# A change to a kernel

A Trainium2 kernel in raw Bass. Each change is traced through the code before it is run; then its result is given, and at the end why.

## The inputs

From the reference program:

~~~python
D_MODEL = 1024
BATCH = 1
SEQ = 512
DEPTH = 1
MLSTM_HEADS = 4
MLSTM_HEAD_DIM = D_MODEL // 8
MLSTM_WIDTH = MLSTM_HEADS * MLSTM_HEAD_DIM
HGRN_HEADS = 4
HGRN_HEAD_DIM = D_MODEL // 8
HGRN_WIDTH = HGRN_HEADS * HGRN_HEAD_DIM
MIX_WIDTH = MLSTM_WIDTH + HGRN_WIDTH
CONV_WIDTH = 4
MLSTM_CHUNK = 64
HGRN_CHUNK = 16
D_FF = ((8 * D_MODEL // 3 + 255) // 256) * 256
FFN_RESIDUAL_WEIGHT = 0.5
EPS = 1e-6
N_MOD = 9
M_NEG = -1e30
PROJ_SPLITS = [MLSTM_WIDTH, MLSTM_WIDTH, MLSTM_WIDTH, MLSTM_WIDTH, 2 * MLSTM_HEADS,
               HGRN_WIDTH, HGRN_WIDTH, HGRN_WIDTH, HGRN_WIDTH]
PROJ_WIDTH = sum(PROJ_SPLITS)
PROJ_IDX = list(np.cumsum(PROJ_SPLITS)[:-1])
DEPTH_2 = 2
N_MIXERS = 2
D_FF_2 = 4 * D_MODEL
NORM_EPS = 1e-6
GLA_HEADS = 4
GLA_DK = D_MODEL // 2 // GLA_HEADS
GLA_DV = D_MODEL // GLA_HEADS
GLA_GATE_RANK = 16
GLA_TAU = 16.0
GLA_CHUNK = 64
GLA_IN = 2 * GLA_HEADS * GLA_DK + 2 * D_MODEL + GLA_GATE_RANK
DIFF_HEADS = 8
DIFF_DV = 2 * DIFF_DH
Q_BLOCK = 128
def setup_inputs(seed=0):
    out = dict(first_inputs(seed))
    for name, value in second_inputs(seed + 1).items():
        if name != "x":
            out[name + "_2"] = value
    return out
def setup_inputs(seed=0):
    import zlib
    import numpy as np
    out = dict(_drawn_inputs(seed))
    spreads = {}
    factors = {'ffn1_pre_g': 4.922,
     'ffn1_post_g': 6.568,
     'mix_pre_g': 2.886,
     'mix_post_g': 3.35,
     'mlstm_conv_b': 64.0,
     'mlstm_norm_g': 20.392,
     'hgrn_lb_logits': 2.69,
     'hgrn_norm_g': 4.793,
     'ffn2_pre_g': 5.425,
     'ffn2_post_g': 7.495,
     'gla_b_a_2': 4.99,
     'gla_b_r_2': 8.0,
     'gla_norm_g_2': 5.782,
     'diff_lambda_2': 2.817,
     'diff_subln_g_2': 6.263}
    for name, (base, spread) in spreads.items():
        noise = np.random.default_rng([zlib.crc32(name.encode()), seed]).standard_normal(out[name].shape)
        drawn = base * np.exp(spread * noise) if base else spread * noise
        out[name] = __import__('jax').numpy.asarray(drawn.astype(out[name].dtype))
    for name, factor in factors.items():
        out[name] = (out[name] * factor).astype(out[name].dtype)
    return out
~~~

## The kernel

This version passes the check below. Parts that the changes do not touch are left out, as marked.

~~~python
import math
from collections import deque
from contextlib import ExitStack
import numpy as np
import concourse.bass as bass
from concourse import mybir
S = 512
D = 1024
NT = D // 128
EPS = 1e-6
NRAW = 6
NW = 4
# ... lines 13 to 35 left out
MIX_ORDER = [("hq", 0, 4), ("mif", 0, 1), ("hf", 0, 4)]
# ... lines 37 to 39 left out
MIX_ORDER += [("mv", 0, 4), ("mo", 0, 4), ("wout", 0, 8)]
# ... lines 41 to 45 left out
    at, out = 0, {}
# ... lines 47 to 76 left out
        self.make, self.sem, self.count, self.at, self.emptied = make, {}, {}, {}, {}
# ... lines 78 to 80 left out
    def up(self, kind, *key, bank=None):
        if kind not in self.sem:
            self.sem[kind] = self.make("s_" + kind)
        n = self.count[kind] = self.count.get(kind, 0) + 1
        if self.rehearsal:
            assert (kind, key) not in self.at, (kind, key)
            self.at[kind, key] = n
            if bank is not None:
                self.emptied[bank] = (kind, key)
        assert self.at[kind, key] == n, (kind, key)
        return self.sem[kind], 1
    def on(self, kind, *key):
        if self.rehearsal:
            return None, 1
        return self.sem[kind], self.at[kind, key]
# ... lines 96 to 100 left out
        self.turn, self.before = deque(range(len(self.tiles))), {}
# ... lines 102 to 105 left out
        before, self.before[b], self.of[key] = self.before.get(b), key, b
# ... lines 107 to 109 left out
    def at(self, *key):
        return self.tiles[self.of.get(key, 0)]
# ... lines 112 to 116 left out
        self.engine, self.seen = engine, {}
    def wait_ge(self, sem, value):
        if sem is None:
            return
        if self.seen.get(sem.name, 0) < value:
            self.seen[sem.name] = value
            self.engine.wait_ge(sem, value)
# ... lines 124 to 140 left out
def plan(k, dram):
    lin, ada, marks = [], {}, {}
# ... lines 143 to 146 left out
    def add(name, tag, width=1024):
        add_units(name, tag, 0, dram[name].shape[0], width)
    for b, n in (("ffn1", 3), ("mix", 0), ("ffn2", 3)):
        if b == "mix":
            for part in MIX_ORDER:
                add_units("w_" + part[0], part[0], part[1], part[2], 256 if part[0] == "mif" else 1024)
            continue
# ... lines 154 to 158 left out
    for layer in range(2):
        if layer == 0:
            for part in ("gq", "ga", "gk", "gv", "gr", "go"):
# ... lines 162 to 183 left out
    k.lin, k.stream = lin, stream
    k.home, k.before, at = [], [], 0
    holds = {}
    for u, (name, i, tag, width) in enumerate(lin):
        halves = (0,) if tag in ("do0", "do1") else (0, 1)
        at += at % 2 * (len(halves) - 1)
        k.home.append((at // 2 % NW, 512 * (at % 2)))
        spots = [(at + i) % (2 * NW) for i in halves]
# ... lines 192 to 203 left out
        self.k, self.e, self.w, self.sig, self.u, self.ahead = k, e, Once(e), k.sig, 0, deque()
# ... lines 205 to 208 left out
class Pe(Engine):
    def bank(self, *key, hold=False):
        tile, before = self.k.banks.take(key, hold)
# ... lines 212 to 215 left out
        w, sig, e, k = self.w, self.sig, self.e, self.k
        xh, xl, lo, st = x
# ... lines 218 to 227 left out
        slot, at = k.home[u]
# ... lines 229 to 248 left out
        w, sig = self.w, self.sig
        us = [self.count(tag) for _ in range(many)]
# ... lines 251 to 262 left out
    def first_units(self, tags, x, hi, before):
        w, sig, e, k = self.w, self.sig, self.e, self.k
        xh, xl, lo, st = x
        us = [self.count(tag) for tag in tags]
# ... lines 267 to 273 left out
        def low(kt, u, t):
            key = (*st, kt) if t else (*st, kt, 0)
            w.wait_ge(*sig.on(lo, *key))
            mm = e.matmul(half_of(outs[u], t), k.whi[:, k.home[u][0], 128 * kt:128 * kt + 128], half_of(xl[:, kt, :], t),
                          start=False, stop=kt == NT - 1)
            if t and kt == NT - 1:
                mm.then_inc(*sig.up("lin", u))
        for t in range(2):
            for kt in range(NT):
# ... lines 283 to 288 left out
                for u in us[0:2] if kt else ():
                    low(kt - 1, u, t)
            for u in us[0:2]:
                low(NT - 1, u, t)
            if t == 0:
                outs[us[2]] = self.bank("u", us[2])
            for kt in range(NT):
                high(kt, us[2], t)
                low(kt, us[2], t)
    def half_totals(self, st, t):
        k, w, sig = self.k, self.w, self.sig
# ... lines 300 to 314 left out
        w, sig, e, k = self.w, self.sig, self.e, self.k
        xh, xl, lo, st = x
        us = [self.count(tag) for tag in tags]
# ... lines 318 to 342 left out
        w, sig, e, k = self.w, self.sig, self.e, self.k
        xh, xl, lo, st = x
# ... lines 345 to 360 left out
    def four(self, tags, x, hi, early, lag, between=None):
        w, sig, e, k = self.w, self.sig, self.e, self.k
        xh, xl, lo, st = x
        us = [self.count(tag) for tag in tags]
        outs = [self.bank("u", u) for u in us]
        def high(kt, group):
            w.wait_ge(*sig.on(hi, *st, kt))
            c = slice(128 * kt, 128 * kt + 128)
            for u in group:
                w.wait_ge(*sig.on("wlo", u))
                out = outs[u - us[0]]
                e.matmul(out, k.whi[:, k.home[u][0], c], xh[:, kt, :], start=kt == 0, stop=False)
                e.matmul(out, k.wlo[:, k.home[u][0], c], xh[:, kt, :], start=False, stop=False)
        def low(kt, u):
            w.wait_ge(*sig.on(lo, *st, kt))
            mm = e.matmul(outs[u - us[0]], k.whi[:, k.home[u][0], 128 * kt:128 * kt + 128], xl[:, kt, :], start=False,
                          stop=kt == NT - 1)
            if kt == NT - 1:
                mm.then_inc(*sig.up("lin", u))
        groups = (us[0:early], us[early:])
        for n in range(NT + lag):
            for kt, group in zip((n, n - lag), groups):
                if between and group == groups[1]:
                    between(n)
                if not 0 <= kt < NT:
                    continue
                high(kt, group)
                for u in group:
                    for at in range(max(kt - 1, 0), kt if kt < NT - 1 else NT):
                        low(at, u)
# ... lines 391 to 400 left out
        w, sig, k = self.w, self.sig, self.k
# ... lines 402 to 411 left out
        out, before = self.k.banks.next()
# ... lines 413 to 433 left out
    def turned_rows(self, key, tile, sel, bank, hold=False):
# ... lines 435 to 444 left out
    def bridge(self, st):
        w, sig, k = self.w, self.sig, self.k
        out, hz, cz = self.bank("S", st), self.bank("hz", st), self.bank("cz", st)
# ... lines 448 to 450 left out
        self.wide_column(hz, k.tm(0), True, False)
        w.wait_ge(*sig.on("sq", st, 7))
        self.wide_column(out, k.tm(5), False, True).then_inc(*sig.up("tot", st))
        w.wait_ge(*sig.on("hz", st, 7))
        self.wide_column(hz, k.tm(1), False, True).then_inc(*sig.up("tot", "hz", st))
        w.wait_ge(*sig.on("czsum", st))
        self.wide_column(cz, k.tm(6), True, True).then_inc(*sig.up("tot", "cz", st))
        self.root(st, 0)
# ... lines 459 to 468 left out
    def root(self, st, warm=2):
        if warm:
            self.warm(warm)
        self.w.wait_ge(*self.sig.on("rrow", st))
        self.spread(("R", st), self.k.rs, 0)
        if warm:
            self.warm(warm)
    def ffn(self, st, counts, gated):
        k = self.k
        y = (k.yhi, k.ylo, "ylo", (st,))
        def up(g):
            tag, n = f"{st}_up{g}", counts[g] * (2 if gated else 1)
            done = 0
            if g == 0:
                done = 4 if gated else 3
                if not gated:
                    self.first_units([tag] * 3, y, "yhi", {"mlp0": "gla", "mlp1": "diff"}[st])
                elif st == "ffn1":
                    self.four([tag] * 4, y, "yhi", 2, 3, self.shift_ahead)
# ... lines 488 to 494 stand in the diff
            a = (k.ahi[st][g % 2], k.alo[st][g % 2], "alo", (st, g))
            last = not gated and g == len(counts) - 1
            for n in range(NT - HALVED[st] if last else NT):
# ... lines 498 to 505 left out
        if gated:
# ... lines 507 to 510 left out
    def decay(self, st, q, kk, bg):
        w, sig, e, k = self.w, self.sig, self.e, self.k
# ... lines 513 to 518 left out
        for h in range(4):
            w.wait_ge(*(sig.on("qin", st, h) if st == "mix" else sig.on("qdec", st, h, -1)))
# ... lines 521 to 523 left out
        for n, hh in enumerate(k.levels[st]):
            for h in range(4):
# ... lines 526 to 528 left out
                if hh <= 64:
                    scores(h, n)
                    continue
# ... lines 532 to 541 left out
        w, sig, e, k = self.w, self.sig, self.e, self.k
# ... lines 543 to 546 left out
        at = 0
# ... lines 548 to 551 left out
                wd = 384 - 128 * j
                e.matmul(out[:, 128 * (j + 1):512], v, atto[:, h, at:at + wd], start=False, stop=False)
                at += wd
        mm.then_inc(*sig.up("mixv", st, i))
# ... lines 556 to 562 stand in the diff
        w.wait_ge(*sig.on("gquad"))
        e.matmul(out[0:8, :], k.cst[:, QUAD_C:QUAD_C + 8], k.tm(3)[:, 0:S], start=True, stop=True).then_inc(
            *sig.up("gsel", "sum"))
        for _ in range(3):
# ... lines 567 to 591 left out
        self.decay("mix", k.hq, k.hk, bg)
# ... lines 593 to 596 left out
        for h in range(4):
            self.mix_values("mix", h, h, k.vals, 128 * h)
# ... lines 599 to 662 left out
        x = (k.yhi, k.ylo, "ylo", ("mixx",))
        order = [4, 5, 6, 7, 0, 1, 2, 3]
        self.pair(["wout", "wout"], x, "yhi", order, lambda kt: mlstm_spreads() if kt == 0 else None)
        for _ in range(6):
            self.linear("wout", x, order)
        self.bridge("mix")
# ... lines 669 to 675 stand in the diff
            out = self.bank("gz", i)
            w.wait_ge(k.s_a2, 16)
            w.wait_ge(*sig.on("galr"))
            e.matmul(out, k.tm(0)[:, 128 * i:128 * i + 128], k.tm(1)[:, 0:S], start=True,
# ... lines 680 to 690 left out
        self.decay("gla", k.gq, k.gk, bg)
# ... lines 692 to 718 left out
        x = (k.yhi, k.ylo, "ylo", ("glax",))
        self.pair(["go", "go"], x, "yhi", hook=second)
        for _ in range(6 - HALVED["gla"]):
            self.linear("go", x)
        self.last_units("gla", "go", lambda kt: (k.yhi[:, kt, :], k.ylo[:, kt, :]), ("ylo", "glax"), HALVED["gla"])
    def diff(self):
        w, sig, e, k = self.w, self.sig, self.e, self.k
        y = (k.yhi, k.ylo, "ylo", ("diff",))
        self.first_units(["dqkv"] * 3, y, "yhi", "mlp0")
# ... lines 728 to 829 left out
    def program(self):
# ... lines 831 to 835 left out
        self.root("start", 0)
# ... lines 837 to 839 left out
        self.mix()
# ... lines 841 to 847 left out
class Act(Engine):
# ... lines 849 to 851 left out
    def prep_to(self, u):
        k, w = self.k, self.w
        while self.ready <= min(u, len(k.lin) - 1):
            n = self.ready
            if k.lin[n][2] in QUADRANTS:
                self.ready += 1
                continue
            width = k.lin[n][3]
            slot, times = k.slot("lin", n)
            w.wait_ge(k.s_raw[slot], 16 * times)
            for old in k.before[n]:
                w.wait_ge(*self.sig.on("lin", old))
            home, at = k.home[n]
            self.e.activation(k.whi[:, home, at:at + width], k.raw[:, slot, 0:width],
                              k.ACT.Copy).then_inc(*self.sig.up("whi", n))
            self.ready += 1
    def unit(self, tag):
        u = self.ahead.popleft() if self.ahead else self.count(tag)
        self.prep_to(u + NW - 1)
        return u
    def four(self, tags):
        self.ahead.extend([self.count(tag) for tag in tags])
        self.prep_to(self.ahead[0] + NW)
    def pair(self, tags, hook=None):
        us = [self.count(tag) for tag in tags]
        self.prep_to(us[0] + NW - 1)
        if hook:
            hook()
        self.prep_to(us[0] + NW)
        return us
    def tokens(self, tag, kind, first, dst):
        us = [self.count(tag) for _ in range(4)]
        self.prep_to(us[0] + NW + 1)
# ... lines 885 to 888 left out
        self.prep_to(us[0] + NW + 2)
# ... lines 890 to 898 left out
    def last_units(self, st, g, tag, nx=None, v_shift=None):
        k, w, sig, e = self.k, self.w, self.sig, self.e
        first = NT - HALVED[st]
        us = [self.count(tag) for _ in range(first, NT)]
        self.prep_to(us[-1])
# ... lines 904 to 907 left out
        def root(t):
            c = slice(2 * t, 2 * t + 2)
            w.wait_ge(*sig.on("tot", st, t))
            e.activation(k.rs[:, c], k.banks.at("S", st)[:, c], k.ACT.Sqrt, bias=k.eps, scale=1.0 / D).then_inc(
                *sig.up("rsq", st, t, bank=("S", st) if t else None))
        def high(n, t):
            w.wait_ge(*sig.on("scaled", nx, n, t))
            w.wait_ge(*sig.on("mod", v_shift))
            e.activation(half_of(k.yhi[:, n, :], t), half_of(k.tm(n)[:, 0:S], t), k.ACT.Identity,
                         bias=k.mod[:, 8 * v_shift + n:8 * v_shift + n + 1]).then_inc(
                *sig.up("yhi", nx, n, *(() if t else (0,))))
        self.ready_root()
        if nx:
            self.prep_to(us[-1] + 1)
        for n in range(first, NT):
            squared(n, 0)
        root(0)
        if nx is None:
            for n in range(first, NT):
                squared(n, 1)
            root(1)
            return
        squared(5, 1)
        self.prep_to(us[-1] + 2)
# ... lines 932 to 934 left out
        self.prep_to(us[-1] + 3)
# ... lines 936 to 940 left out
        root(1)
        high(7, 0)
        self.prep_to(us[-1] + 4)
        for n in range(NT):
            high(n, 1)
    def bridge_square(self, st, n, z):
        k, w, sig = self.k, self.w, self.sig
        if n == 7:
            self.ready_root()
        if n >= 2:
            w.wait_ge(*sig.on("sqadd", st, n - 1))
            w.wait_ge(*sig.on("czadd", st, n - 1))
        self.square("sq", (st, n), k.tm(4 if n == 0 else 5)[:, 0:S], z)
        w.wait_ge(*sig.on("coef", st + "z"))
        self.e.activation(k.tm(6 if n == 0 else 7)[:, 0:S], z, k.ACT.Square, scale=k.coef[:, 8 + n:9 + n]).then_inc(
            *sig.up("cz", st, n))
    def root(self, st):
        k = self.k
        self.w.wait_ge(*self.sig.on("tot", st))
        self.w.wait_ge(k.s_cst, 16)
        sums = k.banks.at("S", st)[:, 0:4] if st == "start" else k.banks.at("S", st)[:, 0:S:128]
        self.e.activation(k.rs[:, 0:4], sums, k.ACT.Sqrt, bias=k.eps,
                          scale=1.0 / D).then_inc(*self.sig.up("rsq", st, bank=("S", st) if st != "start" else None))
# ... lines 964 to 971 left out
    def prenorm(self, st, sums, v_shift):
        k, w, sig = self.k, self.w, self.sig
# ... lines 974 to 977 left out
        self.root(sums[:-1])
        self.prep_to(self.u + NW - 1)
# ... lines 980 to 982 left out
        for n in range(NT):
            w.wait_ge(*sig.on("scaled", st, n))
            w.wait_ge(*sig.on("mod", v_shift))
            self.e.activation(k.yhi[:, n, :], k.tm(n)[:, 0:S], k.ACT.Identity,
                              bias=k.mod[:, 8 * v_shift + n:8 * v_shift + n + 1]).then_inc(*sig.up("yhi", st, n))
# ... lines 988 to 992 left out
    def first_norm(self):
        k, w, sig = self.k, self.w, self.sig
        self.root("start")
        for n in range(NT):
            self.prep_to((0, 1, 1, 2, 3, 3, 3, 3)[n])
            w.wait_ge(*sig.on("scaled", "ffn1", n))
            w.wait_ge(*sig.on("mod0", n))
            self.e.activation(k.yhi[:, n, :], k.tm(n)[:, 0:S], k.ACT.Identity,
                              bias=k.mod[:, n:n + 1]).then_inc(*sig.up("yhi", "ffn1", n))
    def ffn(self, st, counts, gated):
        k, w, sig, e = self.k, self.w, self.sig, self.e
        fn = k.ACT.Silu if gated else k.ACT.Relu
        before = []
        def up(g):
            for i in range(counts[g]):
                tag, first = f"{st}_up{g}", (g, i) == (0, 0)
                if first:
                    self.four([tag] * 4)
                u = self.unit(tag)
                buf = k.tm(len(before) % 4)[:, 0:S]
                w.wait_ge(*sig.on("lin", u))
                if len(before) >= 4:
                    w.wait_ge(*sig.on("alo", *before[-4]))
                before.append((st, g, i))
                e.activation(buf, k.banks.at("u", u), fn).then_inc(*sig.up("hid", st, g, i, bank=("u", u)))
                if gated:
                    self.unit(tag)
                w.wait_ge(*sig.on("hid2", st, g, i))
                if g >= 2 and i == 0:
                    w.wait_ge(*sig.on("lin", k.last[f"{st}_dn{g - 2}"]))
                e.activation(k.ahi[st][g % 2][:, i, :], buf, k.ACT.Copy).then_inc(*sig.up("ahi", st, g, i))
        def down(g):
            for n in range(NT - HALVED[st] if not gated and g == 3 else NT):
                u = self.unit(f"{st}_dn{g}")
                if gated and g == 0:
                    w.wait_ge(*sig.on("lin", u))
                    e.activation(k.yac[st][:, n, :], k.banks.at("u", u), k.ACT.Copy).then_inc(
# ... lines 1030 to 1036 stand in the diff
                    else:
                        self.square_end(st, n)
        up(0)
        for g in range(1, len(counts)):
# ... lines 1041 to 1043 left out
    def to_y(self, st, n, src, *ready):
        self.w.wait_ge(*self.sig.on(*ready))
        hi, _ = self.k.x_in(st, n)
        self.e.activation(hi, d4(src) if len(hi.shape) == 3 else src, self.k.ACT.Copy).then_inc(
            *self.sig.up("yhi", st, n))
    def decay(self, st, bg):
        k, w, sig, e = self.k, self.w, self.sig, self.e
        bg()
        for n, hh in enumerate(k.levels[st]):
            for h in range(4):
                if hh < 128:
                    continue
# ... lines 1056 to 1065 left out
    def mix(self):
        k, w, sig, e, F = self.k, self.w, self.sig, self.e, self.k.ACT
# ... lines 1068 to 1070 left out
        self.four(["hq"] * 4)
        w.wait_ge(*sig.on("ada", 8, 7))
        e.dma_start(k.crow[:, :], k.dram["c_2"]).then_inc(k.s_c, 16)
        for i in range(4):
            u = self.unit("hq")
# ... lines 1076 to 1079 left out
            e.activation(k.hq[:, i, :], k.banks.at("u", u), F.Silu).then_inc(*sig.up("qin", "mix", i, bank=("u", u)))
# ... lines 1081 to 1129 left out
        self.decay("mix", bg)
        while todo:
            bg()
        for h in range(4):
            w.wait_ge(*sig.on("mixv", "mix", h))
            e.activation(k.hq[:, h, :], k.banks.at("mv", "mix", h), F.Copy).then_inc(
                *sig.up("ho", "h", h, bank=("mv", "mix", h)))
            w.wait_ge(*sig.on("ho", "h", h))
            self.square("hsq", ("h", h), k.tm(4 + h)[:, 0:S], k.hq[:, h, :])
# ... lines 1139 to 1152 left out
        def gate(unit=self.unit):
# ... lines 1154 to 1183 left out
        for h in range(4):
            if h == 2:
                gate(self.count)
            self.to_y("mixx", 4 + h, k.hq[:, h, :], "hn", "h", h)
# ... lines 1188 to 1191 left out
                self.to_y("mixx", h, k.mo[:, h, :], "hn", "m", h)
        us = self.pair(["wout", "wout"], mlstm_normed)
        for n in range(NT):
# ... lines 1195 to 1204 stand in the diff
        for i in range(4):
            u = self.unit("gq")
            w.wait_ge(*sig.on("lin", u))
            e.activation(k.gq[:, i, :], k.banks.at("u", u), F.Copy, scale=128.0 ** -0.5).then_inc(
# ... lines 1209 to 1269 left out
        us = self.pair(["go", "go"], lambda: heads_normed(4, 8))
# ... lines 1271 to 1275 left out
    def diff(self):
        k, w, sig, e, F = self.k, self.w, self.sig, self.e, self.k.ACT
        self.four(["dqkv"] * 4)
# ... lines 1279 to 1324 left out
        for s in range(34):
# ... lines 1326 to 1350 left out
            if s == 33:
                self.prep_to(k.first["do"])
# ... lines 1353 to 1365 left out
        for n in range(NT - HALVED["diff"]):
            self.count("do1")
            w.wait_ge(*sig.on("acc", "diff", 1, n))
            if n in (0, 3):
                self.prep_to(k.first["do"] + (1 if n == 0 else 2))
            self.square_end("diff", n)
    def program(self):
        k, w, sig, e = self.k, self.w, self.sig, self.e
# ... lines 1374 to 1388 left out
        self.prenorm("mix", "ffn1h", 3)
        self.mix()
# ... lines 1391 to 1401 left out
class Dve(Engine):
# ... lines 1403 to 1405 left out
    def prep_to(self, u):
        k, w, sig, e, ALU = self.k, self.w, self.sig, self.e, self.k.ALU
        place = k.place["lin", min(u, len(k.lin) - 1)]
        while self.pos <= place:
            n = self.pos
            self.pos += 1
            kind, what = k.stream[n]
            raw = k.raw[:, n % NRAW, :]
            if kind == "lin":
                for v in k.complete.get(what - 4, []):
                    self.need(v)
                if k.lin[what][2] in QUADRANTS:
                    continue
                width = k.lin[what][3]
                w.wait_ge(*sig.on("whi", what))
                home, at = k.home[what]
                e.tensor_tensor(k.wlo[:, home, at:at + width], raw[:, 0:width], k.f(k.whi[:, home, at:at + width]),
                                ALU.subtract).then_inc(*sig.up("wlo", what))
            else:
                self.ada(*what)
    def ada(self, v, n):
        k, w, sig = self.k, self.w, self.sig
        at = 8 * v + n
# ... lines 1429 to 1448 left out
    def unit(self, tag):
        u = self.ahead.popleft() if self.ahead else self.count(tag)
        self.prep_to(u + NW - 1)
        return u
    def four(self, tags):
        self.ahead.extend([self.count(tag) for tag in tags])
        self.prep_to(self.ahead[0] + NW)
    def pair(self, tags, hook=None):
        us = [self.count(tag) for tag in tags]
        self.prep_to(us[0] + NW - 1)
        if hook:
            hook()
        self.prep_to(us[0] + NW)
        return us
    def tokens(self, tag):
        us = [self.count(tag) for _ in range(4)]
        self.prep_to(us[0] + NW + 2)
    def root(self, st):
        self.w.wait_ge(*self.sig.on("rsq", st))
        r = self.k.rs[:, 4:8] if st[-1] == "h" else self.k.rs[:, 0:4]
        self.e.reciprocal(r, r).then_inc(*self.sig.up("rrow", st))
# ... lines 1470 to 1472 left out
    def last_units(self, st, g, tag, v_gate, nx=None, pre=None, v_shift=None, v_scale=None):
        k, w, sig, e, ALU = self.k, self.w, self.sig, self.e, self.k.ALU
        A = k.coef[:, 0:8]
        first = NT - HALVED[st]
        us = [self.count(tag) for _ in range(first, NT)]
        self.prep_to(us[-1])
        def added(n, t):
            if g:
                w.wait_ge(*sig.on("acc", st, g - 1, n))
            self.gated(st, g, n, us[n - first], v_gate, t)
        def root(t):
            r = k.rs[:, 2 * t:2 * t + 2]
            w.wait_ge(*sig.on("rsq", st, t))
            e.reciprocal(r, r).then_inc(*sig.up("rrow", st, t))
        def scaled(n, t):
            w.wait_ge(*sig.on("spread", "R", st, t))
            if nx:
                w.wait_ge(*sig.on("coef", nx))
            e.scalar_tensor_tensor(half_of(k.tm(n)[:, 0:S], t), half_of(k.h[:, n, :], t),
                                   A[:, n:n + 1] if nx else k.pc("final_g_2", n), half_of(k.banks.at("R", st, t), t), ALU.mult,
                                   ALU.mult).then_inc(
                *sig.up("scaled" if nx else "final", *((nx,) if nx else ()), n, t,
                        bank=("R", st, t) if n == 7 else None))
        def low(n, t):
            key = (nx, n) if t else (nx, n, 0)
            w.wait_ge(*sig.on("yhi", *key))
            e.scalar_tensor_tensor(half_of(k.ylo[:, n, :], t), half_of(k.tm(n)[:, 0:S], t),
                                   k.mod[:, 8 * v_shift + n:8 * v_shift + n + 1], half_of(k.f(k.yhi[:, n, :]), t),
                                   ALU.add, ALU.subtract).then_inc(*sig.up("ylo", *key))
        for n in range(first, NT - 1):
            added(n, 0)
        if nx is None:
            added(7, 0)
            root(0)
            added(6, 1)
            for n in range(3):
                scaled(n, 0)
            added(7, 1)
            for n in range(3, NT):
                scaled(n, 0)
            root(1)
            for n in range(NT):
                scaled(n, 1)
# ... lines 1516 to 1521 left out
        self.prep_to(us[-1] + 1)
        added(7, 0)
        root(0)
        added(5, 1)
        scaled(0, 0)
        scaled(1, 0)
        low(0, 0)
        self.prep_to(us[-1] + 2)
        added(6, 1)
        for n in range(2, 5):
            scaled(n, 0)
            low(n - 1, 0)
        added(7, 1)
        for n in range(5, 7):
            scaled(n, 0)
            low(n - 1, 0)
        root(1)
        scaled(7, 0)
        low(6, 0)
        low(7, 0)
        self.prep_to(us[-1] + 3)
        scaled(0, 1)
        for n in range(1, NT):
            scaled(n, 1)
            low(n - 1, 1)
        low(7, 1)
        self.prep_to(us[-1] + 4)
    def first_norm(self, g):
        k, w, sig, e, ALU = self.k, self.w, self.sig, self.e, self.k.ALU
# ... lines 1551 to 1558 left out
        self.root("start")
        e.tensor_copy(k.rs[:, 8:12], k.banks.at("S", "start")[:, 0:4]).then_inc(
            *sig.up("ssum", "start", bank=("S", "start")))
        self.ada(0, 0)
        R = k.banks.at("R", "start")
        def low(n):
            w.wait_ge(*sig.on("yhi", "ffn1", n))
            e.scalar_tensor_tensor(k.ylo[:, n, :], k.tm(n)[:, 0:S], k.mod[:, n:n + 1], k.f(k.yhi[:, n, :]), ALU.add,
                                   ALU.subtract).then_inc(*sig.up("ylo", "ffn1", n))
        for n in range(NT):
# ... lines 1569 to 1579 left out
            e.scalar_tensor_tensor(k.tm(n)[:, 0:S], k.h[:, n, :], A[:, n:n + 1], R, ALU.mult, ALU.mult).then_inc(
                *sig.up("scaled", "ffn1", n, bank=("R", "start") if n == 7 else None))
            if n == 0:
                self.prep_to(0)
# ... lines 1584 to 1586 left out
            low(n)
            if n == 0:
                self.prep_to(1)
            if n + 2 < NT:
                self.ada(1, n + 2)
            if n < 4:
                self.prep_to((1, 1, 2, 3)[n])
# ... lines 1594 to 1600 left out
        k, w, sig = self.k, self.w, self.sig
# ... lines 1602 to 1604 left out
    def bridge_product(self, st, n, z):
        k, w, sig, e = self.k, self.w, self.sig, self.e
        if n >= 2:
            w.wait_ge(*sig.on("dsum", st, n - 1))
        w.wait_ge(*sig.on("coef", st + "z"))
        self.e.scalar_tensor_tensor(k.tm(0 if n == 0 else 1)[:, 0:S], z, k.coef[:, 8 + n:9 + n], k.h[:, n, :],
                                    k.ALU.mult, k.ALU.mult).then_inc(*sig.up("hz", st, n))
        if 0 < n < NT - 1:
# ... lines 1613 to 1618 stand in the diff
    def bridge(self, st, nx, z, g, v_shift, v_scale):
        k, w, sig, e, ALU = self.k, self.w, self.sig, self.e, self.k.ALU
        A, C = k.coef[:, 0:8], k.coef[:, 8:16]
        r, r2, total, t = k.rs[:, 0:4], k.rs[:, 4:8], k.rs[:, 8:12], k.rs[:, 12:16]
        hz, cz = k.banks.at("hz", st)[:, 0:S:128], k.banks.at("cz", st)[:, 0:S:128]
        self.need(v_scale)
        w.wait_ge(*sig.on("mod", v_scale))
# ... lines 1626 to 1631 stand in the diff
        w.wait_ge(*sig.on("tot", "hz", st))
        e.tensor_tensor(t, hz, r, ALU.mult).then_inc(*sig.up("ssum", "step", st, 1, bank=("hz", st)))
        w.wait_ge(*sig.on("ssum", "step", st, 1))
        e.scalar_tensor_tensor(total, t, 2.0, total, ALU.mult, ALU.add).then_inc(*sig.up("ssum", "step", st, 2))
        w.wait_ge(*sig.on("tot", "cz", st))
        w.wait_ge(*sig.on("ssum", "step", st, 2))
        e.tensor_tensor(t, cz, r2, ALU.mult).then_inc(*sig.up("ssum", "step", st, 3, bank=("cz", st)))
        w.wait_ge(*sig.on("ssum", "step", st, 3))
        e.tensor_tensor(total, total, t, ALU.add).then_inc(*sig.up("ssum", "step", st, 4))
        w.wait_ge(*sig.on("ssum", "step", st, 4))
# ... lines 1642 to 1651 stand in the diff
                *sig.up("scaled", nx, n, bank=("R", st + "h") if n == 7 else None))
        def low(n):
            w.wait_ge(*sig.on("yhi", nx, n))
# ... lines 1655 to 1678 stand in the diff
        self.need(v_gate)
        w.wait_ge(*self.sig.on("mod", v_gate))
        w.wait_ge(*self.sig.on("half" if t == 0 else "lin", u))
        h, y = k.h[:, n, :], k.banks.at("half" if t == 0 else "u", u)
# ... lines 1683 to 1686 left out
    def ffn(self, st, counts, gated, v_gate, post_g=None):
        k, w, sig, e, ALU = self.k, self.w, self.sig, self.e, self.k.ALU
        at = 0
        def up(g):
            nonlocal at
            for i in range(counts[g]):
                tag, first = f"{st}_up{g}", (g, i) == (0, 0)
                if first:
                    self.four([tag] * 4)
                buf = k.tm(at % 4)[:, 0:S]
                at += 1
                u = self.unit(tag)
                if gated:
                    u = self.unit(tag)
                    w.wait_ge(*sig.on("lin", u))
                w.wait_ge(*sig.on("hid", st, g, i))
                e.tensor_tensor(buf, buf, k.banks.at("u", u) if gated else buf, ALU.mult).then_inc(
                    *sig.up("hid2", st, g, i, bank=("u", u) if gated else None))
                w.wait_ge(*sig.on("ahi", st, g, i))
                e.tensor_tensor(k.alo[st][g % 2][:, i, :], buf, k.f(k.ahi[st][g % 2][:, i, :]),
                                ALU.subtract).then_inc(*sig.up("alo", st, g, i))
        def down(g):
            for n in range(NT - HALVED[st] if not gated and g == 3 else NT):
                u = self.unit(f"{st}_dn{g}")
                if not gated:
                    if g:
                        w.wait_ge(*sig.on("acc", st, g - 1, n))
                    self.gated(st, g, n, u, v_gate)
                elif g:
                    if g == 1:
                        w.wait_ge(*sig.on("yac", st, n))
                    else:
# ... lines 1719 to 1726 stand in the diff
                        w.wait_ge(*sig.on("acc", st, g, n))
                        self.bridge_product(st, n, yac)
        up(0)
# ... lines 1730 to 1732 left out
        if gated:
            self.coefficients(st, post_g, v_gate, 0.5)
        down(len(counts) - 1)
    def to_y(self, st, n, src):
        self.w.wait_ge(*self.sig.on("yhi", st, n))
# ... lines 1738 to 1740 left out
    def decay(self, st, q, kk, fd, forget, bg):
        k, w, sig, e, ALU = self.k, self.w, self.sig, self.e, self.k.ALU
        attd, end = k.attd[st], 63 if st == "gla" else 0
        for h in range(4):
            w.wait_ge(*sig.on("score", st, h, -1))
            if st == "gla":
# ... lines 1747 to 1749 left out
                continue
# ... lines 1751 to 1755 left out
        for n, hh in enumerate(k.levels[st]):
            for h in range(4):
# ... lines 1758 to 1764 left out
                if hh == 256:
                    continue
# ... lines 1767 to 1777 left out
    def mix(self):
        k, w, sig, e, ALU = self.k, self.w, self.sig, self.e, self.k.ALU
# ... lines 1780 to 1794 left out
        self.four(["hq"] * 4)
        for tag in ("hq", "hq", "hq", "hq", "mif"):
            self.unit(tag)
        for i in range(4):
# ... lines 1799 to 1803 left out
            e.tensor_scalar(k.hk[:, i, :], k.hf[:, i, :], -1.0, 1.0, ALU.mult, ALU.add).then_inc(
                *sig.up("kin_mix", "mix", i))
# ... lines 1806 to 1853 left out
        self.decay("mix", k.hq, k.hk, k.hf, "fg", bg)
# ... lines 1855 to 1875 left out
        def gate(unit=self.unit):
# ... lines 1877 to 1893 left out
        for h in range(4):
            w.wait_ge(*sig.on("spread", "hR", h))
            w.wait_ge(*sig.on("ghq", h))
            e.tensor_tensor(k.hq[:, h, :], k.hq[:, h, :], k.banks.at("hR", h), ALU.mult).then_inc(
# ... lines 1898 to 1912 left out
        for h in range(2):
            self.to_y("mixx", 4 + h, k.hq[:, h, :])
        self.columns_root("hroot", ("m",), k.hs[1], "dabs", "sqrt")
        for h in range(2, 4):
            self.to_y("mixx", 4 + h, k.hq[:, h, :])
# ... lines 1918 to 1921 left out
                *sig.up("hn", "m", h, bank=("mR", h)))
        def mlstm_normed():
            for h in range(4):
                self.to_y("mixx", h, k.mo[:, h, :])
# ... lines 1926 to 1937 stand in the diff
        chunks = k.tm(6)[:, 0:S]
        for tag in ("gq", "gq", "gq", "gq"):
            self.unit(tag)
        u = self.unit("ga")
# ... lines 1942 to 1954 left out
        for i in range(4):
# ... lines 1956 to 1963 left out
            e.tensor_tensor(k.gq[:, i, :], k.gq[:, i, :], k.gf[:, i, :], ALU.mult).then_inc(
# ... lines 1965 to 1975 left out
        self.decay("gla", k.gq, k.gk, k.gf, "gfd", bg)
# ... lines 1977 to 2002 left out
        us = self.pair(["go", "go"], second)
        for n in range(NT - HALVED["gla"]):
            self.gated("gla", 0, n, us[n] if n < 2 else self.unit("go"), 11)
    def diff(self):
        k, w, sig, e, ALU = self.k, self.w, self.sig, self.e, self.k.ALU
        self.four(["dqkv"] * 4)
# ... lines 2009 to 2071 left out
        for s in range(34):
# ... lines 2073 to 2087 left out
            for n in k.d_out.get(s - 1, ()):
                self.gated("diff", 0, n, self.unit("do0"), 17)
# ... lines 2090 to 2110 left out
        self.prep_to(k.first["do"])
# ... lines 2112 to 2117 left out
        for n in range(NT - HALVED["diff"]):
            w.wait_ge(*sig.on("acc", "diff", 0, n))
            self.gated("diff", 1, n, self.count("do1"), 17)
            if n in (1, 3):
                self.prep_to(k.first["do"] + (1 if n == 1 else 2))
    def program(self):
        k, w, sig, e, pc = self.k, self.w, self.sig, self.e, self.k.pc
        self.first_norm(pc("ffn1_pre_g", 0, 8))
        self.ffn("ffn1", FFN_GROUPS, True, 2, pc("ffn1_post_g", 0, 8))
        self.bridge("ffn1", "mix", lambda n: k.yac["ffn1"][:, n, :], pc("mix_pre_g", 0, 8), 3, 4)
        self.mix()
        self.bridge("mix", "ffn2", k.mix_out, pc("ffn2_pre_g", 0, 8), 6, 7)
        self.ffn("ffn2", FFN_GROUPS, True, 8, pc("ffn2_post_g", 0, 8))
        self.bridge("ffn2", "gla", lambda n: k.yac["ffn2"][:, n, :], pc("norm_g_2", 0, 8), 9, 10)
# ... lines 2132 to 2139 left out
class Pool(Engine):
    def squares(self, st):
        k, w, sig, ALU = self.k, self.w, self.sig, self.k.ALU
# ... lines 2143 to 2157 left out
    def bridge(self, st):
        k, w, sig, ALU = self.k, self.w, self.sig, self.k.ALU
        for n in range(1, 7):
            for kind, total in (("sq", 4), ("cz", 6)):
                w.wait_ge(*sig.on(kind, st, n))
# ... lines 2163 to 2171 stand in the diff
        for h in range(4 if st == "gla" else 0):
            kv = kk[:, h, :].rearrange("p (b i) -> p b i", i=64)
            last = fd[:, h, :].rearrange("p (b i) -> p b i", i=64)[:, :, 63]
            w.wait_ge(*sig.on("score", st, h, -1))
# ... lines 2176 to 2190 left out
    def program(self):
        k, w, sig, e, ALU = self.k, self.w, self.sig, self.e, self.k.ALU
        self.bridge("ffn1")
        self.decay("mix", k.hk, k.hf, "fg", "kin_mix")
        for h in range(4):
# ... lines 2196 to 2198 left out
            e.tensor_tensor(k.hq[:, h, :], k.hq[:, h, :], k.hg[:, h, :], ALU.mult).then_inc(*sig.up("ghq", h))
# ... lines 2200 to 2204 left out
        self.bridge("mix")
# ... lines 2206 to 2225 left out
class Sp(Engine):
    def program(self):
        k, w, sig, e = self.k, self.w, self.sig, self.e
# ... lines 2229 to 2238 left out
        for n, (kind, what) in enumerate(k.stream):
            slot = n % NRAW
            if n < 4:
                continue
# ... lines 2243 to 2248 left out
            if kind == "ada":
# ... lines 2250 to 2252 left out
                continue
# ... lines 2254 to 2257 left out
            if what == k.first["dqkv"] + NW - 1:
# ... lines 2259 to 2266 left out
def build_program(nc, dram, out):
# ... lines 2268 to 2273 left out
    with ExitStack() as ctx:
# ... lines 2275 to 2279 left out
        k.yhi = sb("yhi", [128, NT, S], f32r)
        k.ylo = sb("ylo", [128, NT, S], f32r)
        k.raw = sb("raw", [128, NRAW, 1024])
        k.whi = sb("whi", [128, NW, 1024], f32r)
        k.wlo = sb("wlo", [128, NW, 1024], f32r)
# ... lines 2285 to 2295 left out
        k.tm = lambda i: tmps[:, i, :]
# ... lines 2297 to 2299 left out
        k.banks = Banks([ctx.enter_context(nc.psum_tensor(f"bank{i}", [128, S], fp32))[:, :] for i in range(8)])
        k.ahi, k.alo, k.yac, k.attd, k.atto = {}, {}, {}, {}, {}
        def hidden(st, counts):
            with ExitStack() as s:
                if st[0] == "f":
                    k.yac[st] = sb(f"{st}_y", [128, NT, S], fp32, s)
# ... lines 2306 to 2311 left out
        with ExitStack() as s:
            k.mqk = sb("mqk", [128, 8, S], fp32, s)
            k.vals = sb("vals", [128, 4, S], fp32, s)
            k.hq = sb("hq", [128, 4, S], fp32, s)
# ... lines 2316 to 2318 left out
            attd = k.attd["mix"] = sb("attd", [128, 4, 4, 128], fp32, s)
            atto = k.atto["mix"] = sb("atto", [128, 4, 768], fp32, s)
# ... lines 2321 to 2325 left out
        k.mix_out = lambda n: attd[:, n, :, :].rearrange("p j t -> p (j t)") if n < 4 else k.hk[:, n - 4, :]
        hidden("ffn2", FFN_GROUPS)
        with ExitStack() as s:
            qk = sb("gqk", [128, 8, S], fp32, s)
            k.gq, k.gk = qk[:, 0:4, :], qk[:, 4:8, :]
# ... lines 2331 to 2357 left out
        k.sig = Signals(sem)
# ... lines 2359 to 2366 left out
        k.x_in = lambda st, kt: six[kt] if st == "diffx" and kt < 6 else (k.yhi[:, kt, :], k.ylo[:, kt, :])
# ... lines 2368 to 2379 left out
        k.levels = {"mix": ALL_LEVELS, "gla": GLA_LEVELS}
# ... lines 2381 to 2440 left out
        gate, up, down = (x[f"{b}_w_{p}"][0] for p in ("gate", "up", "down"))
# ... lines 2442 to 2487 left out
~~~

## The check

Each version is built for the chip and then run in the instruction-level simulator with its race detector on. The run must end, and the outputs must be finite and agree with the reference within bounds. A version can fail by a data race, a semaphore race, a deadlock, NaN or inf, wrong values, a read of memory that it has not written, or a refusal by the build. The simulator fills memory that was never written with NaN and refuses most reads of bytes that still belong to an earlier tile.

## Change 1, to the kernel above

~~~diff
--- before.py
+++ after.py
@@ -488,7 +488,7 @@
                     for i in range(3):
                         k.banks.let_go(("shift", i))
                 else:
-                    self.four([tag] * 4, y, "yhi", 3, 2)
+                    self.four([tag] * 4, y, "yhi", 4, 0)
             for _ in range(done, n):
                 self.linear(tag, y)
         def down(g):
@@ -556,7 +556,7 @@
     def mix(self):
         w, sig, e, k = self.w, self.sig, self.e, self.k
         y = (k.yhi, k.ylo, "ylo", ("mix",))
-        self.four(["hq"] * 4, y, "yhi", 3, 2)
+        self.four(["hq"] * 4, y, "yhi", 4, 0)
         self.quadrants("mif", "mix")
         self.linear("hf", y)
         out = self.bank("mif")
@@ -669,7 +669,7 @@
     def gla(self):
         w, sig, e, k = self.w, self.sig, self.e, self.k
         y = (k.yhi, k.ylo, "ylo", ("gla",))
-        self.four(["gq"] * 4, y, "yhi", 3, 2)
+        self.four(["gq"] * 4, y, "yhi", 4, 0)
         self.quadrants("ga", "gla")
         first_key = self.linear("gk", y, hold=True)
         for i in range(4):
@@ -1030,7 +1030,7 @@
                         *sig.up("yac", st, n, bank=("u", u)))
                 if g == len(counts) - 1:
                     if n == NT - 1:
-                        self.prep_to(self.u + NW - 2)
+                        self.prep_to(self.u + NW - (1 if gated else 2))
                     w.wait_ge(*sig.on("acc", st, g, n))
                     if gated:
                         self.bridge_square(st, n, k.yac[st][:, n, :])
@@ -1195,10 +1195,13 @@
             u = us[n] if n < 2 else self.unit("wout")
             w.wait_ge(*sig.on("lin", u))
             if n == NT - 1:
-                self.prep_to(self.u + NW - 2)
+                self.bridge_square("mix", n, k.banks.at("u", u))
+                self.prep_to(self.u + NW - 1)
+                w.wait_ge(*sig.on("hz", "mix", n))
             e.activation(k.mix_out(n), k.banks.at("u", u), F.Copy).then_inc(*sig.up("yac", "mix", n, bank=("u", u)))
-            w.wait_ge(*sig.on("yac", "mix", n))
-            self.bridge_square("mix", n, k.mix_out(n))
+            if n < NT - 1:
+                w.wait_ge(*sig.on("yac", "mix", n))
+                self.bridge_square("mix", n, k.mix_out(n))
     def gla(self):
         k, w, sig, e, F = self.k, self.w, self.sig, self.e, self.k.ACT
         self.four(["gq"] * 4)
@@ -1613,6 +1616,8 @@
             w.wait_ge(*sig.on("hz", st, n))
             self.add(st, n, k.tm(1)[:, 0:S])
         if n == NT - 1:
+            if st != "mix":
+                self.prep_to(self.u + NW - 1)
             w.wait_ge(*sig.on("czadd", st, 6))
             w.wait_ge(*sig.on("cz", st, 7))
             e.tensor_tensor(k.tm(6)[:, 0:S], k.tm(6)[:, 0:S], k.tm(7)[:, 0:S], k.ALU.add).then_inc(*sig.up("czsum", st))
@@ -1626,6 +1631,7 @@
         e.scalar_tensor_tensor(A, k.mod[:, 8 * v_scale:8 * v_scale + 8], 1.0, g, ALU.add,
                                ALU.mult).then_inc(*sig.up("coef", nx))
         self.need(v_shift)
+        self.prep_to(self.u + NW - 1)
         self.root(st)
         w.wait_ge(*sig.on("rrow", st))
         e.tensor_tensor(r2, r, r, ALU.mult).then_inc(*sig.up("ssum", "step", st, 0))
@@ -1642,10 +1648,15 @@
         e.tensor_scalar(total, total, 0.0, None, ALU.max).then_inc(*sig.up("ssum", st))
         R, R2 = k.banks.at("R", st), k.banks.at("R", st + "h")
         def post(n):
+            if (st, n) == ("mix", NT - 1):
+                w.wait_ge(*sig.on("yac", st, n))
             e.scalar_tensor_tensor(k.tm(n)[:, 0:S], z(n), C[:, n:n + 1], R, ALU.mult, ALU.mult).then_inc(
                 *sig.up("post", st, n, bank=("R", st) if n == 7 else None))
+        def added(n):
+            w.wait_ge(*sig.on("post", st, n))
+            e.tensor_tensor(k.h[:, n, :], k.h[:, n, :], k.tm(n)[:, 0:S], ALU.add).then_inc(*sig.up("hv", st, n))
         def scaled(n):
-            w.wait_ge(*sig.on("hp" if n else "hv", st, n))
+            w.wait_ge(*sig.on("hv", st, n))
             w.wait_ge(*sig.on("coef", nx))
             w.wait_ge(*sig.on("spread", "R", st + "h"))
             e.scalar_tensor_tensor(k.tm(n)[:, 0:S], k.h[:, n, :], A[:, n:n + 1], R2, ALU.mult, ALU.mult).then_inc(
@@ -1655,24 +1666,14 @@
             e.scalar_tensor_tensor(k.ylo[:, n, :], k.tm(n)[:, 0:S], k.mod[:, 8 * v_shift + n:8 * v_shift + n + 1],
                                    k.f(k.yhi[:, n, :]), ALU.add, ALU.subtract).then_inc(*sig.up("ylo", nx, n))
         w.wait_ge(*sig.on("spread", "R", st))
-        post(0)
-        self.root(st + "h")
-        w.wait_ge(*sig.on("post", st, 0))
-        e.tensor_tensor(k.h[:, 0, :], k.h[:, 0, :], k.tm(0)[:, 0:S], ALU.add).then_inc(*sig.up("hv", st, 0))
-        post(1)
-        scaled(0)
-        post(2)
-        for n in range(1, NT):
+        for n in range(NT):
+            post(n)
+            if n == 0:
+                self.root(st + "h")
+            added(n)
             scaled(n)
-            if n == 1:
-                low(0)
-                post(3)
-                continue
-            low(n - 1)
-            if n == 2:
-                self.prep_to(self.u + NW - 1)
-            if n + 2 < NT:
-                post(n + 2)
+            if n:
+                low(n - 1)
         low(7)
     def gated(self, st, g, n, u, v_gate, t=None):
         k, w = self.k, self.w
@@ -1719,8 +1720,6 @@
                         w.wait_ge(*sig.on("acc", st, g - 1, n))
                     w.wait_ge(*sig.on("lin", u))
                     yac = k.yac[st][:, n, :]
-                    if g == 2 and n == NT - 1:
-                        self.prep_to(self.u + NW - 2)
                     e.tensor_tensor(yac, yac, k.banks.at("u", u), ALU.add).then_inc(
                         *sig.up("acc", st, g, n, bank=("u", u)))
                     if g == 2:
@@ -1926,12 +1925,9 @@
         us = self.pair(["wout", "wout"], mlstm_normed)
         self.coefficients("mix", k.pc("mix_post_g", 0, 8), 5, 1.0)
         for n in range(NT):
-            if n >= 2:
-                self.unit("wout")
-            if n == NT - 1:
-                self.prep_to(self.u + NW - 2)
-            w.wait_ge(*sig.on("yac", "mix", n))
-            self.bridge_product("mix", n, k.mix_out(n))
+            u = us[n] if n < 2 else self.unit("wout")
+            w.wait_ge(*(sig.on("yac", "mix", n) if n < NT - 1 else sig.on("lin", u)))
+            self.bridge_product("mix", n, k.mix_out(n) if n < NT - 1 else k.banks.at("u", u))
     def gla(self):
         k, w, sig, e, ALU = self.k, self.w, self.sig, self.e, self.k.ALU
         self.four(["gq"] * 4)
@@ -2163,9 +2159,6 @@
                 w.wait_ge(*(sig.on(kind + "add", st, n - 1) if n > 1 else sig.on(kind, st, 0)))
                 acc = k.tm(total)[:, 0:S]
                 self.e.tensor_tensor(acc, acc, k.tm(total + 1)[:, 0:S], ALU.add).then_inc(*sig.up(kind + "add", st, n))
-        for n in range(1, NT):
-            w.wait_ge(*sig.on("post", st, n))
-            self.e.tensor_tensor(k.h[:, n, :], k.h[:, n, :], k.tm(n)[:, 0:S], ALU.add).then_inc(*sig.up("hp", st, n))
     def decay(self, st, kk, fd, forget, kin):
         k, w, sig = self.k, self.w, self.sig
         end = 63 if st == "gla" else 0
~~~

### Trace

**1. The hunks.**
- Pe `ffn`, `mix`, `gla`: `four(..., 3, 2)` becomes `four(..., 4, 0)`; touches `wlo`, `yhi`, `ylo`, `lin`, four `("u", u)` banks.
- Act `down`: gated stages prepare to `self.u + NW - 1` at n = 7; touches `whi`, `s_raw`, `lin`.
- Act `mix`, n = 7: `bridge_square` reads bank `("u", u)`, prepares one unit more, waits on `hz`, then copies to `mix_out(7)`.
- Dve `bridge_product`: `prep_to(self.u + NW - 1)` at n = 7 outside mix.
- Dve `bridge`: the same `prep_to` before `root(st)`.
- Dve `post`, `added`, `scaled`: new `yac` wait; the `h += tm(n)` add moves to DVE under `hv`.
- Dve bridge loop: post, added, scaled, low per n.
- Dve `down`: `prep_to(self.u + NW - 2)` removed.
- Dve `mix`, n = 7: waits on `lin`, passes bank `("u", u)` to `bridge_product`.
- Pool `bridge`: the `hp` loop removed.

**2. `four` with early 4, lag 0.** `groups = (us[0:4], [])`, and n runs 0..7. For the empty group `high` still executes `w.wait_ge(*sig.on(hi, *st, kt))`, a repeat that `Once` drops, and issues no matmul. For the full group: kt = 0 gives `range(0, 0)`, no `low`; kt = 1 gives `low(0)`; kt = 4 gives `low(3)`; kt = 7 gives `range(6, 8)`. Every kt gets one `low` per unit and `lin` fires once per unit at kt = 7. `between` is None in the three changed calls. All four `wlo` are now needed at kt = 0, which the next step tests.

**3. Can the earlier preparation deadlock?** `count` is left out; `four` uses `self.ahead[0] + NW` on a fresh count, so `self.u` is taken as the next unit, U. `prep_to(U + 3)` writes `whi` of U..U+3 into the four homes last held by U-4..U-1. Its waits are `s_raw` and `w.wait_ge(*self.sig.on("lin", old))`. The newest old unit is U-1, the unit of n = 7.
- ffn1, ffn2: ACT prepares U+3 before `acc(st, 2, 7)`. `lin(U-1)` needs `wlo(U-1)`, made by DVE in an earlier `unit` call, and a free bank, released by DVE's `acc` of an earlier unit. Neither needs ACT past this point. The raw slot of U+3 is refilled after DVE consumes the entry six places back, and DVE's `unit(U-1)` reaches U+2 after `hz(6)`. `hz(6)` waits on `dsum(5)`, not on ACT at n = 7.
- The removed DVE `prep_to(self.u + NW - 2)` equals `unit`'s `u + NW - 1` with u = U-1, so it carried no wait of its own.
- DVE `bridge_product` waits on `whi(U+3)` before `cz(st, 7)`; ACT issues that `whi` before `cz(7)`. The order agrees.
- mix: ACT issues squares, `whi(U+3)`, then waits on `hz("mix", 7)`. DVE issues `hz(7)` after `lin` and `dsum(6)`, and skips its `prep_to` through `if st != "mix"`. No cycle.
- In gla, U+4 is `ga`; whether it is in `QUADRANTS` is in left-out lines, and that `prep_to` is unchanged.

No cycle shows in the printed lines.

**4. Operands in PSUM.** ScalarE may read PSUM, so both squares of the bank are legal. DVE's `scalar_tensor_tensor(k.tm(1), z, k.coef, k.h, ...)` has one PSUM tensor input, z; `coef` is a pointer scalar. The Trainium skill, "PSUM — Partial Sum Buffer", allows one tensor input from PSUM. Pool never receives z; it adds `tm` buffers only. Both readers follow `lin(u)`, attached to the last matmul.

**5. Who touches bank `("u", u)` at n = 7 of mix, and in what order?** Three ACT reads and one DVE read.
- ACT read 1: `self.square("sq", (st, n), k.tm(5)..., z)`, after `lin`, `ready_root`, `sqadd(6)`, `czadd(6)`.
- ACT read 2: the `Square` into `k.tm(7)`, signal `cz`.
- ACT read 3: the Copy, after `w.wait_ge(*sig.on("hz", "mix", n))`. This one is ordered behind the DVE read.
- DVE read: the `hz` product, after `lin(u)`, `dsum(6)` and `coef("mixz")`.

Is the DVE read ordered against ACT reads 1 and 2? DVE's waits on `czadd(6)` and `cz(7)` come after the `hz` instruction in `bridge_product`. `dsum(6)` comes from DVE's own `self.add`. Its last wait on ACT is `yac("mix", 6)`, or `whi(U+2)` inside `unit`, both issued before ACT's n = 7 reads. ACT's wait on `hz` comes after both squares. Nothing orders the pair, and `lin(u)` releases both engines at once, each reading all 128 partitions and 512 columns of one bank.

The same page warns that a ScalarE read with a VectorE read on one bank and quadrant raises `PSUM_COLLISION`, reads against reads included, and that colliding readers mostly get wrong data. Before the change both engines read the SBUF copy `mix_out(7)`, where two reads do not conflict. This is a PSUM bank conflict.

**6. Release of that bank.** The Copy carries `bank=("u", u)` and follows `hz(7)`; ScalarE's queue is strict FIFO and the squares precede it. The next matmul into the bank waits on `yac("mix", 7)`. In Pe `bridge` three banks are taken, then `("R", "mix")`; if one is this bank, `yac(7)` needs `hz(7)`, `whi(U+3)` and the squares' own waits, none of them behind PE's bridge. The release holds against the DVE read.

**7. `mix_out(7)` = `k.hk[:, 3, :]`.** Its DVE reader is now `post(7)` only, guarded by the new `w.wait_ge(*sig.on("yac", st, n))`. For n = 0..6 DVE waited on `yac` in `mix`. The write precedes the read.

**8. The new bridge loop.** n = 0: `post(0)` writes `tm(0)`, `root`, `added(0)` waits on `post`, `scaled(0)` waits on `hv`, `coef`, `spread`. n = 3: `post(3)` writes `tm(3)`, `added(3)`, `scaled(3)`, `low(2)` waits on `yhi(nx, 2)`. n = 7 ends with `low(6)`, `low(7)`. Overwrites of `tm(0..7)` follow `spread("R", st)`, which follows `rrow`, `rsq` and `tot`; `tm(6)` and `tm(1)` follow the `tot cz` and `tot hz` waits. `added(n)` writes `h[n]`, last read by `hz(n)`, which `tot hz` covers. Some other writers of `tm(2)`, `tm(3)` are in left-out lines.

**9. The removed Pool loop.** It took the waits on `post(st, 1..7)` and the `hp` signals with it. `scaled` was the printed consumer of `hp` and now uses `hv`. Pool goes on to `decay`, whose printed accesses wait on `score`; the rest of it is left out. `hv` now counts eight per bridge, and `on` reads each value from the rehearsal table.

**10. Weighing.** Steps 2 to 4 and 6 to 9 close on printed waits. Step 5 does not: the DVE `hz` product and the two ACT squares read one PSUM bank with no semaphore between them. The missing order holds on every schedule, and it is met at the end of mix, after ffn1 has run through the new bridge. The doubt is whether the detector reports two reads from different engines; the check counts a PSUM bank conflict as a data race. The forecast is a failure by bank conflict at n = 7 of `wout`.

Verdict before the run: it fails with a data race (chance of passing: 30 in 100).

### Result

The version failed with a data race.

~~~text
PsumBankConflict: PSUM bank conflict (core 0): DVE READ(bank5) and the earlier Activation READ(bank5) both use PSUM bank 5, partitions 0-31, and nothing orders them: the earlier instruction is Activation instruction #365 and engine DVE is only synchronized with Activation instructions through #363.
Prior Instruction I-12576 : ACT Activation wait:S[s_czadd]>=12 out=[dt.float32@tmps_set+2580:[[4128, 128], [1, 512]]] in=[dt.float32@bank5_set:[[512, 128], [1, 512]], 0, 1, 0] func=ActivationFunctionType.Square  update:S[s_sq]++1
Current Instruction I-15704 : DVE TensorScalarPtr wait:S[s_dsum]>=19 out=[dt.float32@tmps_set+516:[[4128, 128], [1, 512]]] in=[dt.float32@bank5_set:[[512, 128], [1, 512]], dt.float32@coef_set+15:[[16, 128], [1, 1]], dt.float32@h_sb_set+3584:[[4096, 128], [1, 512]]] op0=AluOpType.mult reverse0=False op1=AluOpType.mult reverse1=False apply_transpose=False is_tensor_scalar_addr=False is_scalar_tensor_tensor=True is_tensor_tensor_scan=False negate_second_output=False  update:S[s_hz]++1
~~~

## Trying a fix

Step 5 found this fault. Activation #365, which updates `s_sq`, is ACT read 1 of bank5; the DVE instruction updating `s_hz` is the `hz` product, synchronized only through #363. DVE must wait for the later square's `cz` too, which covers both ACT squares.

~~~diff
--- before.py
+++ after.py
@@ -1928,4 +1928,6 @@
             u = us[n] if n < 2 else self.unit("wout")
             w.wait_ge(*(sig.on("yac", "mix", n) if n < NT - 1 else sig.on("lin", u)))
+            if n == NT - 1:
+                w.wait_ge(*sig.on("cz", "mix", n))
             self.bridge_product("mix", n, k.mix_out(n) if n < NT - 1 else k.banks.at("u", u))
     def gla(self):
~~~

The bank's readers become a chain: the two ACT squares, `cz`, the DVE product, `hz`, then the ACT Copy. ACT reaches both squares before it waits on `hz`, and their waits on `czadd(6)`, `sqadd(6)` and `coef` need nothing from `hz(7)`, so no cycle shows. The remaining risk is a second fault in ffn2, gla or left-out lines that the early stop hid; a pass is the likelier outcome. Chance of passing: 82 in 100.

The patched version passed the check.

The run confirms that the `cz` wait closes the conflict, and no second fault showed in the simulator; the patched version was not run on a chip. The patch cures the fault and gives up the overlap of DVE's `hz` product with the two ACT squares at n = 7. "DVE must wait for the later square's `cz`" is too strong: an ACT wait on `hz` ahead of both squares would order the pair as well.

## Why change 1 failed

The deciding rule is in the Trainium skill, "PSUM — Partial Sum Buffer": two engines may not use one bank and quadrant at once, reads included. Before the change ACT alone read the bank, through the Copy into `k.mix_out(n)`, and both engines read that SBUF copy after the `yac` wait.

A chip would be harmed whenever the reads overlap: that page measures a collision error and mostly wrong data for colliding readers.

The trace in hindsight. Step 5 decided it, and its pair is the reported one.

One phrase in step 5 is false: "`lin(u)` releases both engines at once". ACT waits further on `s_czadd>=12` and DVE on `s_dsum>=19`; neither wait orders the pair.

The result settles the doubt of step 10: the detector reports two reads from different engines.

Step 3 rested on left-out lines for `count`, which it said, and for `k.before` and the raw-slot refill, which it did not; step 5 did so for the source of `dsum`, and step 6 for the wait that a new taker of the bank makes, neither of which said so; steps 8 and 9 said so themselves. Step 10 therefore says too much with "Steps 2 to 4 and 6 to 9 close on printed waits". Step 3 is also too wide in "`prep_to(U + 3)` writes `whi` of U..U+3": `unit` at n = 7 has already prepared through U+2, so only U+3 is left to write.

The patched version keeps every hunk of the change and passed, which agrees with steps 3 and 6 to 9 in finding no further fault, though no hunk was tested alone.

To carry over. When a change makes ScalarE and VectorE read a matmul result straight from PSUM instead of from its SBUF copy, check that every ScalarE and VectorE pair that shares a 32-partition quadrant of that bank is ordered by semaphores, directly or through a chain of waits, reads against reads included. A shared wait on the matmul's signal orders each reader behind TensorE, not behind the other reader.
